# Rescheduling of weight-residual DMAs, the attention output-projection matmul order, and down-projection prefetches

A Trainium2 kernel in Tile, reviewed for correctness before it was run.

## The reference

~~~python
import math
import jax, jax.numpy as jnp
from jax import lax
import numpy as np
D_MODEL = 1024
BATCH = 1
SEQ = 512
DEPTH = 1
D_RNN = D_MODEL // 2
N_RNN_BLOCKS = 8
RNN_BLOCK = D_RNN // N_RNN_BLOCKS
CONV_WIDTH = 4
CONV_LEFT = 2
LRU_C = 8.0
N_ATTN_HEADS = 8
HEAD_DIM = 64
D_ATTN = N_ATTN_HEADS * HEAD_DIM
DILATED_PATTERNS = ((128, 1), (512, 4), (2048, 16))
Q_BLOCK = 128
N_BUCKETS = 32
MAX_DISTANCE = 1024
D_MIX = D_RNN + D_ATTN
D_IN = 2 * D_RNN + 3 * D_ATTN
D_FF = 4 * D_MODEL
EPS = 1e-6
NEG_INF = -1e30
kernel_name = "hybrid_rglru_dilated_attn_block"
def rms_norm(x, g):
    xf = x.astype(jnp.float32)
    y = xf * lax.rsqrt(jnp.mean(xf * xf, axis=-1, keepdims=True) + EPS)
    return (y * g.astype(jnp.float32)).astype(x.dtype)
def t5_bucket(rel):
    nb = N_BUCKETS // 2
    max_exact = nb // 2
    ret = jnp.where(rel > 0, nb, 0)
    n = jnp.abs(rel)
    nf = jnp.maximum(n, 1).astype(jnp.float32)
    large = max_exact + (jnp.log(nf / max_exact) / math.log(MAX_DISTANCE / max_exact)
                         * (nb - max_exact)).astype(jnp.int32)
    large = jnp.minimum(large, nb - 1)
    return ret + jnp.where(n < max_exact, n, large)
def centred_depthwise_conv(x, w, b):
    S = x.shape[1]
    xp = jnp.pad(x, ((0, 0), (CONV_LEFT, CONV_WIDTH - 1 - CONV_LEFT), (0, 0)))
    y = b
    for k in range(CONV_WIDTH):
        y = y + xp[:, k:k + S] * w[k]
    return y
def rg_lru(x, wa, ba, wx, bx, lam, reverse):
    B, S, _ = x.shape
    xb = x.reshape(B, S, N_RNN_BLOCKS, RNN_BLOCK)
    r = jax.nn.sigmoid((jnp.einsum('bsnc,ncd->bsnd', xb, wa).reshape(B, S, D_RNN) + ba).astype(jnp.float32))
    i = jax.nn.sigmoid((jnp.einsum('bsnc,ncd->bsnd', xb, wx).reshape(B, S, D_RNN) + bx).astype(jnp.float32))
    log_a = -LRU_C * jax.nn.softplus(-lam.astype(jnp.float32)) * r
    a = jnp.exp(log_a)
    b_in = jnp.sqrt(-jnp.expm1(2.0 * log_a)) * (i * x.astype(jnp.float32))
    def combine(c1, c2):
        a1, b1 = c1
        a2, b2 = c2
        return a1 * a2, a2 * b1 + b2
    _, h = lax.associative_scan(combine, (a, b_in), reverse=reverse, axis=1)
    return h
def dilated_attention(q, k, v, rel_bias):
    B, S, H, Dh = q.shape
    nb = S // Q_BLOCK
    scale = Dh ** -0.5
    pats = []
    for window, dil in DILATED_PATTERNS:
        half = window // (2 * dil)
        offs = jnp.arange(-half, half + 1, dtype=jnp.int32) * dil
        bias = rel_bias[t5_bucket(offs)].astype(jnp.float32).T
        pats.append((offs, bias))
    q_blocks = q.reshape(B, nb, Q_BLOCK, H, Dh).transpose(1, 0, 2, 3, 4)
    def one_block(args):
        qb, n = args
        pos = n * Q_BLOCK + jnp.arange(Q_BLOCK, dtype=jnp.int32)
        outs, lses = [], []
        for offs, bias in pats:
            kpos = pos[:, None] + offs[None, :]
            valid = (kpos >= 0) & (kpos < S)
            kidx = jnp.clip(kpos, 0, S - 1)
            kg = k[:, kidx]
            vg = v[:, kidx]
            logits = jnp.einsum('bqhd,bqjhd->bhqj', qb, kg).astype(jnp.float32) * scale
            logits = logits + bias[None, :, None, :]
            logits = jnp.where(valid[None, None], logits, NEG_INF)
            lse = jax.nn.logsumexp(logits, axis=-1)
            p = jnp.exp(logits - lse[..., None])
            outs.append(jnp.einsum('bhqj,bqjhd->bqhd', p.astype(v.dtype), vg).astype(jnp.float32))
            lses.append(lse)
        w = jax.nn.softmax(jnp.stack(lses, axis=0), axis=0)
        w = jnp.transpose(w, (0, 1, 3, 2))[..., None]
        o = jnp.sum(w * jnp.stack(outs, axis=0), axis=0)
        return o.astype(q.dtype)
    out = lax.map(one_block, (q_blocks, jnp.arange(nb, dtype=jnp.int32)))
    return out.transpose(1, 0, 2, 3, 4).reshape(B, S, H * Dh)
def setup_inputs(seed: int = 0) -> dict:
    key = jax.random.key(seed)
    ks = jax.random.split(key, 24)
    f32 = jnp.float32
    def nrm(k, shape, s):
        return jax.random.normal(k, shape, f32) * s
    def gain(k, shape):
        return 1.0 + 0.02 * jax.random.normal(k, shape, f32)
    def lam(k):
        u = jax.random.uniform(k, (DEPTH, D_RNN), f32, minval=0.9, maxval=0.999)
        s = u ** (1.0 / LRU_C)
        return jnp.log(s) - jnp.log1p(-s)
    return {
        "x": jax.random.normal(ks[0], (BATCH, SEQ, D_MODEL), f32),
        "attn_norm_g": gain(ks[1], (DEPTH, D_MODEL)),
        "w_in": nrm(ks[2], (DEPTH, D_MODEL, D_IN), D_MODEL ** -0.5),
        "conv_w": nrm(ks[3], (DEPTH, CONV_WIDTH, D_RNN), CONV_WIDTH ** -0.5),
        "conv_b": nrm(ks[4], (DEPTH, D_RNN), 0.01),
        "lru_wa_fwd": nrm(ks[5], (DEPTH, N_RNN_BLOCKS, RNN_BLOCK, RNN_BLOCK), RNN_BLOCK ** -0.5),
        "lru_ba_fwd": nrm(ks[6], (DEPTH, D_RNN), 0.01),
        "lru_wx_fwd": nrm(ks[7], (DEPTH, N_RNN_BLOCKS, RNN_BLOCK, RNN_BLOCK), RNN_BLOCK ** -0.5),
        "lru_bx_fwd": nrm(ks[8], (DEPTH, D_RNN), 0.01),
        "lru_lam_fwd": lam(ks[9]),
        "lru_wa_bwd": nrm(ks[10], (DEPTH, N_RNN_BLOCKS, RNN_BLOCK, RNN_BLOCK), RNN_BLOCK ** -0.5),
        "lru_ba_bwd": nrm(ks[11], (DEPTH, D_RNN), 0.01),
        "lru_wx_bwd": nrm(ks[12], (DEPTH, N_RNN_BLOCKS, RNN_BLOCK, RNN_BLOCK), RNN_BLOCK ** -0.5),
        "lru_bx_bwd": nrm(ks[13], (DEPTH, D_RNN), 0.01),
        "lru_lam_bwd": lam(ks[14]),
        "rel_bias": nrm(ks[15], (N_BUCKETS, N_ATTN_HEADS), 0.5),
        "norm_rnn_g": gain(ks[16], (DEPTH, D_RNN)),
        "norm_attn_g": gain(ks[17], (DEPTH, D_ATTN)),
        "w_out": nrm(ks[18], (DEPTH, D_MIX, D_MODEL), D_MIX ** -0.5),
        "mlp_norm_g": gain(ks[19], (DEPTH, D_MODEL)),
        "w_up": nrm(ks[20], (DEPTH, D_MODEL, D_FF), D_MODEL ** -0.5),
        "w_down": nrm(ks[21], (DEPTH, D_FF, D_MODEL), D_FF ** -0.5),
        "final_norm_g": gain(ks[22], (D_MODEL,)),
    }
def reference(x, attn_norm_g, w_in, conv_w, conv_b,
              lru_wa_fwd, lru_ba_fwd, lru_wx_fwd, lru_bx_fwd, lru_lam_fwd,
              lru_wa_bwd, lru_ba_bwd, lru_wx_bwd, lru_bx_bwd, lru_lam_bwd,
              rel_bias, norm_rnn_g, norm_attn_g, w_out,
              mlp_norm_g, w_up, w_down, final_norm_g):
    B, S, _ = x.shape
    for l in range(DEPTH):
        h = rms_norm(x, attn_norm_g[l])
        proj = h @ w_in[l]
        xr, gate, q, k, v = jnp.split(
            proj, [D_RNN, 2 * D_RNN, 2 * D_RNN + D_ATTN, 2 * D_RNN + 2 * D_ATTN], axis=-1)
        xr = centred_depthwise_conv(xr, conv_w[l], conv_b[l])
        h_f = rg_lru(xr, lru_wa_fwd[l], lru_ba_fwd[l], lru_wx_fwd[l], lru_bx_fwd[l], lru_lam_fwd[l], False)
        h_b = rg_lru(xr, lru_wa_bwd[l], lru_ba_bwd[l], lru_wx_bwd[l], lru_bx_bwd[l], lru_lam_bwd[l], True)
        y_rnn = (h_f + h_b).astype(x.dtype) * jax.nn.gelu(gate)
        qh = q.reshape(B, S, N_ATTN_HEADS, HEAD_DIM)
        kh = k.reshape(B, S, N_ATTN_HEADS, HEAD_DIM)
        vh = v.reshape(B, S, N_ATTN_HEADS, HEAD_DIM)
        y_attn = dilated_attention(qh, kh, vh, rel_bias)
        mix = jnp.concatenate([rms_norm(y_rnn, norm_rnn_g[l]), rms_norm(y_attn, norm_attn_g[l])], axis=-1)
        x = x + mix @ w_out[l]
        h = rms_norm(x, mlp_norm_g[l])
        x = x + jnp.square(jax.nn.relu(h @ w_up[l])) @ w_down[l]
    return rms_norm(x, final_norm_g)
_drawn_inputs = setup_inputs
def setup_inputs(seed=0):
    import zlib
    import numpy as np
    out = dict(_drawn_inputs(seed))
    spreads = {}
    factors = {'lru_ba_fwd': 41.056,
     'lru_bx_fwd': 31.713,
     'lru_ba_bwd': 41.651,
     'lru_bx_bwd': 30.773,
     'norm_rnn_g': 74.933,
     'norm_attn_g': 79.315,
     'mlp_norm_g': 14.172,
     'final_norm_g': 22.615}
    for name, (base, spread) in spreads.items():
        noise = np.random.default_rng([zlib.crc32(name.encode()), seed]).standard_normal(out[name].shape)
        drawn = base * np.exp(spread * noise) if base else spread * noise
        out[name] = __import__('jax').numpy.asarray(drawn.astype(out[name].dtype))
    for name, factor in factors.items():
        out[name] = (out[name] * factor).astype(out[name].dtype)
    return out
~~~

## The kernel before

This version passed the check below.

Parts that the change does not touch are left out, as marked.

~~~python
import math
from collections import deque
from contextlib import ExitStack
import numpy as np
import concourse.bass as bass
import concourse.tile as tile
from concourse import mybir
from concourse._compat import with_exitstack
from concourse.masks import make_identity
FT = mybir.dt.float32
FR = mybir.dt.float32r
AF = mybir.ActivationFunctionType
OP = mybir.AluOpType
P = 128
S = 512
D = 1024
KD = D // P
NH = 8
DH = 64
NBUCK = 32
MAXD = 1024
PATTERNS = ((128, 1), (512, 4), (2048, 16))
EPS = 1e-6
LRU_C = 8.0
NEG = -1e30
DFF = 4096
NF = DFF // P
PRE = 6
SC = (20, 21, 22, 23, 24, 25, 26, 27, 40, 41, 43, 45, 47, 49, 51, 53)
HF = NF // 2
NQ = HF // 4
TH = S // 2
NL = 3
AC = 128
VEC = {}
# ... lines 36 to 41 left out
NVEC = _o
NB3 = 3 * NBUCK + 1
STEPS = (
    "n0 n1 n2 4:11 4:t1 n3 4:t2 4:21 4:22 4:t3 8:11 8:t1 4:t4 8:t2 8:21 8:22 8:t3 12:11 12:t1 8:t4 12:t2 12:22 12:t3 12:21 12:t4",
    "0:11 0:t1 0:21 0:t2 0:22 0:t3 8:11 8:t1 0:t4 8:t2 8:21 8:22 8:t3 12:11 12:t1 8:t4 12:t2 12:21 12:22 12:t3 4:11 4:t1 12:t4 4:t2 4:22 4:t3 4:21 4:t4")
QUADS = ((4, 8, 12), (0, 8, 12, 4))
ON_ACT = {(h, f, k) for h in range(2) for f in QUADS[h] if (h, f) != (0, 4) for k in ("21", "22", "t3", "t4")}
OSEQ = ("11", "21", "s2", "s3", "s4", "s1", "22")
RSEQ = ("11", "s2", "s3", "s4", "s1", "21", "22")
# ... lines 51 to 55 left out
NEAR = 64
NW = 3 * P
CW = 2 * P
# ... lines 59 to 85 left out
def hybrid_kernel(ctx: ExitStack, tc, xw, xn, w_in, w_v, w_out, w_up, w_dn, gates, vecs, rel, onehot, fg, out):
    nc = tc.nc
    consts = ctx.enter_context(tc.tile_pool(name="consts", bufs=1))
    big = ctx.enter_context(tc.tile_pool(name="big", bufs=1))
    stream = ctx.enter_context(tc.tile_pool(name="stream", bufs=3))
    work = ctx.enter_context(tc.tile_pool(name="work", bufs=1))
    dram = ctx.enter_context(tc.tile_pool(name="dram", bufs=1, space=bass.MemoryType.DRAM))
    psum = ctx.enter_context(tc.tile_pool(name="psum", bufs=1, space=bass.MemoryType.PSUM))
# ... lines 94 to 96 left out
    NG = 48
    def g_(name, dt=FT, shape=(P, S)):
        return work.tile(list(shape), dt, name=name, tag="g", bufs=NG)
    def small(name, w):
        return work.tile([P, w], FT, name=name, tag="sm%d" % w, bufs=8)
    def ps_(name, tag):
        return psum.tile([P, S], FT, name=name, tag=tag, bufs={"pj": 4, "gs": 2, "et": 2}[tag])
    def f(t):
        return t.bitcast(FT)
    vt = consts.tile([P, NVEC], FT, name="vt")
# ... lines 107 to 109 left out
    ones = consts.tile([P, P], FT, name="ones")
    nc.vector.memset(ones, 1.0)
    epsb = consts.tile([P, 1], FT, name="epsb")
    nc.vector.memset(epsb, EPS)
    ident = consts.tile([P, P], FT, name="ident")
    make_identity(nc, ident)
    mhalf = consts.tile([P, 4], FT, name="mhalf")
    nc.gpsimd.memset(mhalf, -0.5)
    warm = consts.tile([P, 1], FT, name="warm")
# ... lines 119 to 122 left out
    def softplus_consts():
# ... lines 124 to 126 left out
        cneg = consts.tile([P, 8], FT, name="cneg")
        chalf = consts.tile([P, 8], FT, name="chalf")
# ... lines 129 to 162 left out
    chunks.extend(("o", n) for n in OSEQ)
    cu, cq, cd_ = {}, {}, []
    for h in range(2):
        for kind, f0 in up_steps(h):
# ... lines 167 to 169 left out
            else:
                cq[h, f0, kind] = len(chunks)
                chunks.append((h, kind, f0, "u"))
        cd_.append(len(chunks))
        for a, b in (("11", "s1"), ("s2", "22"), ("s3", "21")):
            for q in range(NQ):
                chunks.extend([(h, a, q), (h, b, q)])
        chunks.extend([(h, "s4", q) for q in range(NQ)])
    C_V, C_G, C_QK, C_WO, C_WA = 4, 8, 12, 20, 27
    raws, splits = {}, {}
    st = {"rc": 0}
    def ublock(h, b, f):
        return w_up[h * HF + f + {"11": 0, "12": 1, "21": 2, "22": 3}[b]]
    def source(c):
        if not isinstance(c, tuple):
            return c
        if c[0] in ("o", "r"):
            return oblock(c[1], c[0] == "o")
        return ublock(*c[:3]) if len(c) == 4 else wblock(*c)
    def oblock(b, half=1):
        return w_out[int(half), int(b[1]) - 1, int(b[0]) - 1]
    def wblock(h, b, q):
        return w_dn[h, int(b[1]) - 1, (int(b[0]) - 1) * NQ + q]
    plain = deque(i for i, c in enumerate(chunks) if c is not None and not (isinstance(c, tuple) and c[1][0] in "st"))
    def emit_dma():
        if plain:
            i = plain.popleft()
            r = stream.tile([P, 1024], FT, name="wraw", tag="wraw", bufs=3)
            nc.sync.dma_start(r, source(chunks[i]))
            raws[i] = r
    held, swap = {}, {}
    ON_DVE = (7, 8, 9)
    BY_DMA = [C_WA + OSEQ.index(w) for w in ("s2", "s3", "s4")]
    for (h, f0, kind), i in cq.items():
        if kind == "11" and (h, f0) != (0, 4):
            swap[i], swap[i + 1] = i + 1, i
    negs = {}
    def conv_neg(i, lo):
        act(lo, raws[i], AF.Copy, scale=-1.0)
        nc.gpsimd.dma_start(lo, raws[i], accum_op=OP.add)
        negs[i] = lo
    def neg_first():
        conv_neg(BY_DMA[0], work.tile([P, 1024], FR, name="tw", tag="tw", bufs=4))
    def conv_hi(i):
        if i < len(chunks):
            i = swap.get(i, i)
            hi = stream.tile([P, 1024], FR, name="whi", tag="whi", bufs=4)
            if i + 1 in BY_DMA[1:]:
                conv_neg(i + 1, stream.tile([P, 1024], FR, name="wlo", tag="wlo", bufs=4))
            splits[i] = (hi,)
            if i in BY_DMA:
                splits[i] += (negs.pop(i),)
            if i in ON_DVE:
                nc.vector.tensor_copy(hi, raws[i])
            else:
                act(hi, raws[i], AF.Copy)
    def conv_lo(i):
        if i < len(chunks):
            i = swap.get(i, i)
            r = raws.pop(i)
            if i not in BY_DMA:
                lo = stream.tile([P, 1024], FR, name="wlo", tag="wlo", bufs=4)
                nc.vector.tensor_tensor(lo, r, f(splits[i][0]), op=OP.subtract)
                splits[i] += (lo,)
            c = chunks[i]
            if isinstance(c, tuple) and c[0] in ("o", "r"):
                if c[1][0] != "s":
                    emit_dma()
                elif c == ("r", "s2"):
                    nc.gpsimd.dma_start(r, oblock("21", 0), accum_op=OP.add)
                    raws[C_WO + RSEQ.index("s4")] = r
            elif isinstance(c, tuple) and len(c) == 4:
                h, kind, f0 = c[:3]
                if kind == "t1" and cq[h, f0, "t2"] not in raws:
                    nc.gpsimd.dma_start(r, ublock(h, "22", f0), accum_op=OP.add)
                    raws[cq[h, f0, "t2"]] = r
                elif kind == "22":
                    t = raws[cq[h, f0, "t3"]]
                    nc.vector.tensor_tensor(t, t, r, op=OP.add)
                elif kind in ("t2", "21"):
                    held[kind] = r
                    if len(held) == 2:
                        t = held.pop("t2")
                        nc.vector.tensor_tensor(t, t, held.pop("21"), op=OP.add)
                        raws[cq[h, f0, "t4"]] = t
                        emit_dma()
                if kind in ("11", "22"):
                    emit_dma()
            elif isinstance(c, tuple) and c[1][0] == "s":
                nxt = {"s1": ("s2", "22"), "s2": ("s4", "21")}.get(c[1])
                if nxt:
                    nc.gpsimd.dma_start(r, wblock(c[0], nxt[1], c[2]), accum_op=OP.add)
                    raws[cd_[c[0]] + {"s2": 2 * NQ + 2 * c[2], "s4": 6 * NQ + c[2]}[nxt[0]]] = r
            else:
                emit_dma()
    def feed(c, k):
        if k == 2:
            conv_hi(c + 3)
        elif k == 4:
            conv_lo(c + 3)
    def feed_q(c, k):
        if k == 1:
            conv_hi(c + 3)
        elif k == 5:
            conv_lo(c + 3)
    def mm3(o, a, b, first, last, on=False):
        nc.tensor.matmul(o, lhsT=a[0], rhs=b[0], start=bool(first), stop=False, skip_group_check=on)
        nc.tensor.matmul(o, lhsT=a[0], rhs=b[1], start=False, stop=False, skip_group_check=on)
        nc.tensor.matmul(o, lhsT=a[1], rhs=b[0], start=False, stop=bool(last), skip_group_check=on)
    gwr = {}
    def gate_load(t):
        gwr[t] = g_("gwr", shape=(P, 4 * DH))
        nc.sync.dma_start(gwr[t], gates[t])
    h_hi = big.tile([P, KD, S], FR, name="h_hi", tag="bigA")
    h_lo = big.tile([P, KD, S], FR, name="h_lo", tag="bigB")
    XW = S + 3 * P
    xwt, w3 = [], []
    for k in range(KD):
        if 4 <= k < 7:
            xwt.append(stream.tile([P, 1024], FT, name="wraw", tag="wraw", bufs=3)[:, :XW])
        else:
            xwt.append(work.tile([P, 1024], FT, name="tw", tag="tw", bufs=4)[:, :XW])
# ... lines 292 to 294 left out
        else:
            nc.sync.dma_start(xwt[k], xw[k])
    sqx = {}
    def cvx(k):
        x, w = xwt[k][:, :S], xwt[k][:, S:]
        act(h_hi[:, k, :], x, AF.Copy, scale=vec("ag", k))
        hi, lo = g_("w3h", FR), g_("w3l", FR)
        if k == 0:
            nc.vector.tensor_copy(hi[:, :3 * P], w)
        else:
            act(hi[:, :3 * P], w, AF.Copy)
        stt(h_lo[:, k, :], x, vec("ag", k), f(h_hi)[:, k, :], op0=OP.mult, op1=OP.subtract)
        nc.vector.tensor_tensor(lo[:, :3 * P], w, f(hi)[:, :3 * P], op=OP.subtract)
        w3.append((hi, lo))
    def sq(k):
        sqx[k] = g_("sqx")
        act(sqx[k], xwt[k][:, :S], AF.Square)
    def addsq(k):
        nc.vector.tensor_tensor(sqx[0], sqx[0], sqx.pop(k), op=OP.add)
    cvx(0)
    next(spc)
    sq(0)
    next(spc)
    for k in range(1, KD):
        cvx(k)
        sq(k)
# ... lines 321 to 330 left out
    def wk(c, k):
        if c < 3:
            return tuple(t[:, c * P:(c + 1) * P] for t in w3[k])
        hi, lo = splits[c]
        return (hi[:, k * P:(k + 1) * P], lo[:, k * P:(k + 1) * P])
    def fan(t, c, n, w):
        base = t[:, c:c + 1]
        return bass.AP(tensor=base.tensor, offset=base.offset, ap=[base.ap[0]] + ([[1, n]] if n > 1 else []) + [[0, w]])
    def rows_of(cols, tag):
        pr = ps_("prow", tag)
        for tt in range(4):
            nc.tensor.transpose(pr[:, tt * P:(tt + 1) * P], cols(tt), ident)
        return pr
    def rstd_cols(ssc, n):
        v = small("rv", 4)
        nc.vector.tensor_scalar(v, ssc, 1.0 / n, EPS, op0=OP.mult, op1=OP.add)
        r = consts.tile([P, 4], FT, name="rcol_%d" % st["rc"])
        st["rc"] += 1
        nc.gpsimd.tensor_tensor(r, v, mhalf, op=OP.pow)
        return r
    def row_tile(cols, tag):
        pr = rows_of(lambda tt: fan(cols, tt, 1, P), tag)
        r = g_("rrow")
        act(r, pr, AF.Copy)
        return r
    def col_sums(ss, tag):
        pc = ps_("pcs", tag)
        for tt in range(4):
            nc.tensor.matmul(pc[:, tt:tt + 1], lhsT=ss[:, tt * P:(tt + 1) * P], rhs=ones[:, 0:1], start=True, stop=True)
        return pc[:, 0:4]
    pxr = {t: ps_("pxr", "pj") for t in range(3)}
    for k in range(KD):
        if k == KD - 1:
            rcol = rstd_cols(col_sums(sqx[0], "et"), D)
        if k < 4:
            for i, (a, b) in enumerate(((0, 0), (0, 1), (1, 0))):
                for t in range(3):
                    nc.tensor.matmul(pxr[t], lhsT=wk(t, k)[a], rhs=hk(k)[b], start=k == 0 and i == 0, stop=False)
            continue
        for t in range(3):
            mm3(pxr[t], wk(t, k), hk(k), False, k == KD - 1)
    relt = consts.tile([NB3, P], FT, name="relt")
    BCOL = (slice(0, NW), slice(NW, NW + CW))
    oht = [work.tile([NB3, S], FT, name="oht", tag="g", bufs=NG)[:, :n] for n in (NW, CW)]
    nbd = dram.tile([NH, NW + CW], FT, name="nbd")
    ohr = []
    relr = consts.tile([NB3, P], FR, name="relr")
    def bias_round(i):
        if i == 0:
            r = slice(NBUCK, 2 * NBUCK)
            nc.vector.tensor_copy(relr, relt)
            nc.vector.tensor_tensor(relr[r], relt[r], f(relr)[r], op=OP.subtract)
        t = work.tile([NB3, S], FR, name="ohr", tag="g", bufs=NG)[:, :(NW, CW)[i]]
        ohr.append(t)
        r = slice(3 * NBUCK, NB3)
        nc.vector.tensor_copy(t, oht[i])
        nc.vector.tensor_tensor(t[r], oht[i][r], f(t)[r], op=OP.subtract)
    def bias_prep():
        for i in range(2):
            n = (NW, CW)[i]
            pbz = ps_("pbias", "pj")
            nc.tensor.matmul(pbz[:, :n], lhsT=relr, rhs=ohr[i], start=True, stop=True)
            nbs = g_("nbs", shape=(NH, S))
            nc.vector.tensor_scalar(nbs[:, :n], pbz[0:NH, :n], -1.0, None, op0=OP.mult)
            nc.scalar.dma_start(nbd[:, BCOL[i]], nbs[:, :n])
    tws = {}
    def load_tw(h):
        t = g_("tb")
        o = nbd.offset + h * (NW + CW)
        near, far = t[:, :2 * P], t[:, 2 * P:2 * P + 7 * 32]
        nc.sync.dma_start(near, bass.AP(tensor=nbd.tensor, offset=o, ap=[[1, 4], [4, 32], [1, 2 * P]]))
        nc.sync.dma_start(far, bass.AP(tensor=nbd.tensor, offset=o + NW, ap=[[0, 4], [1, 32], [1, 7 * 32]]))
        tws[h] = (near, far)
    halves = (slice(0, 64), slice(64, 128))
# ... lines 405 to 424 left out
    def lru_gates(t):
        pg = [ps_("pg", "pj") for _ in range(4)]
        for j in range(2):
            for d in range(2):
                for b in range(2):
                    c = slice((2 * d + j) * DH, (2 * d + j + 1) * DH)
                    nc.tensor.matmul(pg[2 * d + j][halves[b ^ d]], lhsT=gwr[t][halves[b], c], rhs=xc[t][halves[b]], start=True, stop=True)
        for m in (0, 2, 1, 3):
            gact[t, m] = g_("ga")
# ... lines 434 to 503 left out
    def rnn_cols():
        rc[0] = rstd_cols(col_sums(ssy[0], "et"), S)
        rc[2] = consts.tile([P, 4], FT, name="nrc0")
# ... lines 507 to 564 left out
    GATES = {5: 0, 8: 1, 11: 2, 14: 3}
# ... lines 566 to 598 left out
    vb = big.tile([P, 8, S], FT, name="vs", tag="bigC")
# ... lines 600 to 694 left out
    BLOCKS = {"a": ((0, 0), (1, 1), (1, 0), (2, 1)), "b": ((2, 0), (3, 1), (0, 1), (3, 0)), "c": ((0, 2), (1, 2), (2, 2), (3, 2))}
# ... lines 696 to 742 left out
    def o_sum(n, k):
# ... lines 744 to 753 left out
        else:
            stt(o, osum["s2", k], -1.0, at[k + 2][:, tl], op0=OP.mult, op1=OP.subtract)
    def o_part(w, tt, k):
        if w in ("21", "s4"):
            c = slice((w == "s4") * TH + tt * P, (w == "s4") * TH + (tt + 1) * P)
# ... lines 759 to 838 left out
    OEND = {"11": (0, 0), "21": (0, 0), "s1": (1, 1), "22": (0, 1), "s2": (0, 1), "s3": (1, 1), "s4": (1, 0)}
# ... lines 840 to 865 left out
    def load_r(w, bs):
        t = work.tile([P, 1024], FT, name="tw", tag="tw", bufs=4)
# ... lines 868 to 892 left out
    def load_x():
        xb = big.tile([P, KD, S], FT, name="x1", tag="bigA")
# ... lines 895 to 897 left out
        ws = big.tile([P, 4, 1024], FT, name="ws", tag="bigB")
# ... lines 899 to 924 left out
    plan = {(0, 0, 0): [end(0)], (0, 0, 2): [sq_(0), add], (0, 1, 0): [end(1)],
            (0, 1, 1): [sq_(1)],
            (0, 2, 3): [add], (0, 3, 1): [scaled(0)], (0, 3, 4): [op(load_r, "s2", ("11", "12", "22"))],
            (1, 0, 1): [scaled(1)], (1, 0, 2): [end(2)], (1, 1, 1): [op(load_r, "s3", ("12", "22"))],
            (1, 1, 0): [sq_(2)], (1, 1, 2): [end(3)], (1, 1, 3): [scaled(2)], (1, 1, 4): [add],
            (1, 2, 0): [sq_(3)], (1, 2, 2): [scaled(3)], (1, 2, 4): [op(r_hi, "11")],
            (1, 3, 0): [op(r_sum, "s1")], (1, 3, 2): [op(r_lo, "11")], (1, 3, 3): [add], (1, 3, 4): [op(r_sum, "s2")] + [op(first_x, g, n) for n in range(2) for g in range(2)],
            (2, 0, 0): [op(r_hi, "s2")], (2, 0, 1): [op(load_r, "s1", ("11", "12"))], (2, 0, 2): [rnn_cols], (2, 0, 4): [op(r_sum, "s3")],
            (2, 1, 2): [op(r_lo, "s2"), op(r_hi, "s3")], (2, 1, 4): [op(r_sum, "22")],
            (2, 2, 0): [op(r_lo, "s3"), op(r_hi, 2)], (2, 2, 3): [op(r_hi, 3)], (2, 2, 4): [op(r_lo, 2)],
            (2, 3, 2): [op(r_hi, "s1")], (3, 0, 2): [op(r_hi, "22")], (3, 1, 2): [op(r_lo, 3)], (3, 2, 2): [op(r_lo, "s1")], (3, 3, 2): [op(r_lo, "22")]}
    for i in range(3):
# ... lines 937 to 940 left out
    for n in range(PRE):
        fill(1)
    assert not scans
    for key, fs in (((3, 3, 0), [(o_sum, "s3", 0), (o_sum, "s3", 1), (sum_s4,)]),
                    ((3, 3, 4), [(neg_first,)]),
                    ((4, 1, 4), [(o_sum, "s1", 0), (o_sum, "s2", 0), (o_sum, "22", 0)]),
                    ((4, 2, 0), [(o_hi, "11", 0), (o_hi, "11", 1)]),
                    ((4, 2, 1), [(o_lo, "11", 0), (o_lo, "11", 1), (o_hi2, 0)]),
                    ((4, 2, 4), [(o_his, "s3"), (o_lo2, 0)]),
                    ((4, 3, 0), [(o_los, "s3"), (act, warm, epsb, AF.Sqrt)])):
        plan[key] = [op(*a) for a in fs]
    FILL = {(3, u): (1, 1, 1, 0) for u in range(4)}
    FILL.update({(4, 0): (0, 1, 0, 0), (4, 1): (0, 1, 0, 0), (4, 2): (0, 1, 0, 1), (4, 3): (0, 0, 0, 0)})
    for i in range(5):
        for u in range(4):
# ... lines 956 to 984 left out
                att_y(i - 2)
            beside(i, u, 2)
            fill(FILL.get((i, u), (1, 1, 1, 1))[2])
            beside(i, u, 3)
            fill(FILL.get((i, u), (1, 1, 1, 1))[3])
            beside(i, u, 4)
            if i == 0:
                v_far(u)
            if u == 3 and 1 <= i < 4:
                att_av(i - 1)
    assert not plan
    def load_t(half, n, f0):
        t = work.tile([P, 1024], FT, name="tw", tag="tw", bufs=4)
        nc.sync.dma_start(t, ublock(half, "12", f0))
        for b in {"t1": ("11",), "t2": ("11", "22"), "t3": ()}[n]:
            nc.gpsimd.dma_start(t, ublock(half, b, f0), accum_op=OP.add)
        raws[cq[half, f0, n]] = t
    hb, hm, po = {}, {}, {}
    def wo_m(w, tt, k):
        b, tag = {"21": ("c", "pj"), "s1": ("b", "gs"), "22": ("b", "gs")}.get(w, ("a", "et"))
        new = w in ("11", "21", "s1")
        if new and tt == 0 and k == 0:
            po[b] = [ps_("pwo", tag) for _ in range(2)]
        hi, lo = splits[C_WA + OSEQ.index(w)]
        sl = slice(k * S, (k + 1) * S)
        mm3(po[b][tt], o_part(w, tt, k), (hi[:, sl], lo[:, sl]), k == 0 and new, k == 1, True)
    def wo_x(w, tt):
        b = {"21": "c", "s1": "b", "22": "b"}.get(w, "a")
        i, n = OEND[w]
        g = 2 * i + tt
        if w in ("s4", "21", "s1", "22"):
            x1n[g, n] = g_("x1n")
        stt(x1n.get((g, n), x1[g, n]), po[b][tt], (nrc if n else rc[1])[:, g:g + 1], x1[g, n], op0=OP.mult, op1=OP.add)
    def h2_t(k, tag):
        if not hb:
            hb["h"] = big.tile([P, KD, S], FR, name="h2h", tag="bigB")
            hb["l"] = big.tile([P, KD, S], FR, name="h2l", tag="bigC")
        pt = ps_("pxt", tag)
        n, j = k // 4, k % 4
        for tt in range(4):
            nc.tensor.transpose(pt[:, tt * P:(tt + 1) * P], x1n[tt, n][:, j * P:(j + 1) * P], ident)
        act(hb["h"][:, k, :], pt, AF.Copy, scale=vec("mg", k))
        hm[k] = g_("hm")
        act(hm[k], pt, AF.Copy, scale=vec("mg", k))
    def h2_l(k):
        nc.vector.tensor_tensor(hb["l"][:, k, :], hm[k], f(hb["h"])[:, k, :], op=OP.subtract)
    att_av(3)
    att_y(3)
    o_hi2(1)
    o_sum("s1", 1)
    o_sum("s2", 1)
    o_his("s2")
    o_sum("22", 1)
    o_lo2(1)
    fill(5)
    cs = col_sums(ssy[1], "gs")
    rc[1] = consts.tile([P, 4], FT, name="rc1")
    act(rc[1], cs, AF.Sqrt, scale=1.0 / S, bias=epsb)
    nc.vector.reciprocal(rc[1], rc[1])
    nrc = consts.tile([P, 4], FT, name="nrc")
    nc.vector.tensor_scalar(nrc, rc[1], -1.0, None, op0=OP.mult)
    o_los("s2")
    o_his("s1")
    fill(len(fillers))
    o_his("22")
    def cv(j):
        return {0: lambda: conv_hi(C_WA + j), 3: lambda: conv_lo(C_WA + j)}
    BES = {w: cv(i + 3) for i, w in enumerate(OSEQ)}
    BES["21"].update({1: lambda: o_los("s1")})
    BES["s2"].update({1: lambda: o_los("22")})
    BES["s1"].update({1: lambda: h2_t(0, "pj"), 2: lambda: h2_t(1, "pj"), 3: lambda: (conv_lo(C_WA + 8), h2_l(0))})
    BES["22"].update({1: lambda: h2_t(2, "pj"), 2: lambda: (h2_t(3, "pj"), conv_lo(C_WA + 9)), 3: lambda: (h2_l(1), h2_l(2), h2_l(3))})
    for w in OSEQ:
        for i in range(4):
            tt, k = i // 2, i % 2
            wo_m(w, tt, k)
            if k == 1:
                wo_x(w, tt)
            if i in BES[w]:
                BES[w][i]()
        if w in ("s3", "s4", "s1"):
            load_t(0, {"s3": "t1", "s4": "t2", "s1": "t3"}[w], 4)
    h2h, h2l = hb["h"], hb["l"]
    ssn = {}
    r2 = {}
    def x1_sq(tt, n):
        s = small("ssn", 1)
        scr = g_("scr")
        act(scr, x1n[tt, n], AF.Square, accum_out=s)
        ssn[tt, n] = s
        if n == 1:
            r = consts.tile([P, 1], FT, name="r2_%d" % tt)
            nc.vector.tensor_tensor(r, ssn[tt, 0], s, op=OP.add)
            nc.vector.tensor_scalar(r, r, 1.0 / D, EPS, op0=OP.mult, op1=OP.add)
# ... lines 1079 to 1083 left out
    def up_pair(q):
        p = q % (HF // 4)
        if q < HF // 4 or not all((x, t) in rb_done for x in (p, q) for t in range(2)):
            if q >= HF // 4 or not all((p + HF // 4, t) in rb_done for t in range(2)):
                return
            q = p + HF // 4
        for n in ("s1", "s2", "s3", "22"):
            opa[n, p] = g_("as")
        a11, a21, a12, a22 = rb[p, 0], rb.pop((p, 1)), rb[q, 0], rb[q, 1]
        e, s2, s3, s4 = [opa[n, p] for n in ("s1", "s2", "s3", "22")]
        def end():
            stt(s4, s2, -1.0, a12, op0=OP.mult, op1=OP.subtract)
            opdone.add(p)
        opq.append(lambda: nc.vector.tensor_tensor(e, a22, a21, op=OP.subtract))
        opq.append(lambda: stt(s2, a11, -1.0, e, op0=OP.mult, op1=OP.subtract))
        opq.append(lambda: nc.vector.tensor_tensor(s3, a11, a21, op=OP.subtract))
        opq.append(end)
    opq = deque()
# ... lines 1102 to 1105 left out
    def up_evac(ff, p):
        q, c = ff // 2, slice((ff % 2) * TH, (ff % 2 + 1) * TH)
        for t in range(2):
            if (q, t) not in rb:
                rb[q, t] = g_("a")
            act(rb[q, t][:, c], p[:, t * TH:(t + 1) * TH], AF.Relu)
# ... lines 1112 to 1116 left out
    SUMS = ("t1", "t2", "t3", "22")
    hsd = [dram.tile([P, 1024], FT, name="hsd%d" % i) for i in range(4)]
    hsum, hsp = {}, {}
    left, right = slice(0, TH), slice(TH, S)
    def h_sums(k):
# ... lines 1122 to 1125 left out
        a, b = hm.pop(k), hm.pop(k + 4)
        e, s2, s3, s4 = [hsum[n, m][:, c] for n in SUMS]
        nc.vector.tensor_tensor(e, b[:, right], a[:, right], op=OP.subtract)
        stt(s2, a[:, left], -1.0, e, op0=OP.mult, op1=OP.subtract)
        nc.vector.tensor_tensor(s3, a[:, left], a[:, right], op=OP.subtract)
        stt(s4, b[:, left], -1.0, s2, op0=OP.mult, op1=OP.subtract)
        if k % 2:
            for i, n in enumerate(SUMS):
                nc.sync.dma_start(hsd[i][:, m * S:(m + 1) * S], hsum[n, m])
    HSEQ = [(n, m) for n in ("t1", "t2", "22", "t3") for m in range(2)]
    HJ = 20
    def h_load(i):
        n, m = HSEQ[i]
        if i == 6:
            st["hs"] = big.tile([P, 2, S], FT, name="hs", tag="bigA")
# ... lines 1141 to 1187 left out
    def a_parts(w, q):
        return {"11": lambda: rb[q, 0], "21": lambda: rb[q + HF // 4, 0], "s4": lambda: rb[q + HF // 4, 1]}.get(w, lambda: opa[w, q])()
    def a_hi(w, q):
        if w == "s1":
            t = work.tile([P, 1024], FR, name="tw", tag="tw", bufs=4)
            hi, lo = t[:, :S], t[:, S:]
        else:
            hi, lo = g_("ah", FR), g_("al", FR)
        act(hi, a_parts(w, q), AF.Copy)
        opsplit[w, q] = (hi, lo)
    def a_lo(w, q):
        hi, lo = opsplit[w, q]
        nc.vector.tensor_tensor(lo, a_parts(w, q), f(hi), op=OP.subtract)
        if w in ("s1", "s2", "s3", "22"):
            del opa[w, q]
        elif w == "11":
# ... lines 1204 to 1250 left out
        nc.vector.tensor_scalar(o1[:, :AC], xf[tt][:, :AC], r, None, op0=OP.mult)
        nc.sync.dma_start(rows[:, S:S + AC], o1[:, :AC])
    def fin_other(tt):
        fin_half(tt, 1)
        if tt == 3:
            act(sso[3, 1], sso[3, 1], AF.Identity, scale=1.0 / D, bias=epsb)
        xf[tt] = g_("xf")
        nc.vector.tensor_tensor(xf[tt], x1n[tt, 1], fgt[1], op=OP.mult)
    def load_s1(half, ts, qs=range(NQ)):
        for q in qs:
            t = ts[:, q, :]
            nc.sync.dma_start(t, wblock(half, "11", q))
            nc.gpsimd.dma_start(t, wblock(half, "12", q), accum_op=OP.add)
            raws[cd_[half] + 2 * q + 1] = t
    def load_s3(half, q):
        t = work.tile([P, 1024], FT, name="tw", tag="tw", bufs=4)
        nc.sync.dma_start(t, wblock(half, "12", q))
        raws[cd_[half] + 4 * NQ + 2 * q] = t
    def sum_s3(half, q):
        nc.gpsimd.dma_start(raws[cd_[half] + 4 * NQ + 2 * q], wblock(half, "22", q), accum_op=OP.add)
    ts = None
    nr2 = {}
    for half in range(2):
        c0, cd = cu.get((half, 0)), cd_[half]
        rb_done.clear()
        opdone.clear()
        seq = chunks[cd:cd + 7 * NQ]
        todo = deque((w, q) for _, w, q in seq)
        start = 0
        if half == 0:
            start = 3
            pu = [ps_("pu", "pj") for _ in range(start)]
            for k in range(KD):
                if k == 1:
                    for j in range(4, 8):
                        h2_t(j, "et" if j < 6 else "gs")
                        h2_l(j)
                for i in range(start):
                    mm3(pu[i], wk(c0 + i, k), h2k(k), k == 0, k == KD - 1)
                    if i == 0:
                        feed(c0, k)
# ... lines 1292 to 1305 left out
        def scale_neg():
            nonlocal ts
            ts = big.tile([P, NQ, 1024], FT, name="ts", tag="bigA")
            for tt in range(4):
                nr2[tt] = consts.tile([P, 1], FT, name="nr2_%d" % tt)
                nc.vector.tensor_scalar(nr2[tt], r2[tt], -1.0, None, op0=OP.mult)
        def next_a():
            if todo and todo[0][1] in ready:
                a_hi(*todo[0])
                a_lo(*todo.popleft())
        def up_tile(ff, late=()):
            p = ps_("pu", "pj")
            c = cu[half, ff]
            for k in range(KD):
                mm3(p, wk(c, k), h2k(k), k == 0, k == KD - 1)
                feed(c, k)
                if (ff, k) in late:
                    late[ff, k]()
                if k in (1, 3, 5, 7):
                    op_next()
# ... lines 1326 to 1328 left out
        banks, keeps = {}, {}
        def up_step(kind, f0, late):
            bank, keep = banks.setdefault(f0, {}), keeps.setdefault(f0, {})
            x = {"t1": "c", "22": "c", "21": "b"}.get(kind, "a")
            if x not in bank:
                bank[x] = ps_("pu", {"a": "pj" if (half, f0) == (1, 0) else "gs", "b": "pj", "c": "et"}[x])
            c = cq[half, f0, kind]
            hi, lo = splits[c]
            for n in range(8):
                e, k = n // 4, n % 4
                sl = slice(n * P, (n + 1) * P)
                mm3(bank[x][:, e * TH:(e + 1) * TH], (hi[:, sl], lo[:, sl]), h_part(kind, k),
                    n == 0 and kind in ("11", "t1", "21"), n == 7, True)
                feed(c, n)
                if n == 3 and pend_sq and pend_sq[0][0] < st["step"] - 1:
                    pend_sq.popleft()[1]()
                if (f0, kind, n) in late:
                    late[f0, kind, n]()
                if n in (5, 7):
                    op_next()
# ... lines 1349 to 1358 left out
        def load_1(q):
            def run():
                nonlocal ts
                if half == 1 and q == 0:
                    ts = big.tile([P, NQ, 1024], FT, name="ts", tag="bigA")
# ... lines 1364 to 1379 left out
        else:
            late[12, "t3", 4], late[4, "11", 4], late[4, "t2", 1], late[4, "t2", 7] = [load_1(q) for q in range(4)]
        for kind, f0 in up_steps(half)[start:]:
            ready = set(opdone)
            st["step"] = st.get("step", 0) + 1
            if kind == "n":
                up_tile(f0, late)
            else:
                up_step(kind, f0, late)
        while pend_sq:
            pend_sq.popleft()[1]()
# ... lines 1391 to 1395 left out
        def evac(w, tt, p):
# ... lines 1397 to 1402 left out
            elif w == "22":
                add(p, 0, tt, 1)
            elif w == "s3":
                add(p, 1, tt, 1)
            elif w == "21":
                add(p, 0, tt, 0)
            else:
                add(p, 1, tt, 0)
        def dmm(j, dst, tt, k2, c=slice(0, S), new=False):
            _, w, q = seq[j]
            hi, lo = splits[cd + j]
            sl = slice(k2 * S + c.start, k2 * S + c.stop)
            ah, al = opsplit[w, q]
            tsl = slice(k2 * TH + tt * P, k2 * TH + (tt + 1) * P)
            mm3(dst[tt][:, c], (ah[:, tsl], al[:, tsl]), (hi[:, sl], lo[:, sl]), new or q == 0 and k2 == 0 and w in ("11", "s1", "21"), q == NQ - 1 and k2 == 1, True)
        def dfeed(j, m):
            if m == 0:
# ... lines 1420 to 1426 left out
        S3_AT = {5: (0, 1), 6: (2,), 7: (3,)}
        dtag = {"11": "gs", "s1": "et", "21": "pj"}
        dst = {}
        assert len(todo) <= 25
        for j in range(7 * NQ):
            _, w, q = seq[j]
            if q == 0:
                if w in dtag:
                    dst[w] = [ps_("pd", dtag[w]) for _ in range(2)]
                else:
                    dst[w] = dst["s1" if w == "22" else "11"]
            if w == "s4" and half == 1:
                break
            for tt in range(2):
                for k2 in range(2):
                    dmm(j, dst[w], tt, k2)
                    dfeed(j, 2 * tt + k2)
                if q == NQ - 1:
                    evac(w, tt, dst[w][tt])
            if w == "s1":
                del opsplit[w, q]
                load_s3(half, q)
            if j in S3_AT:
                for x in S3_AT[j]:
                    sum_s3(half, x)
            if half == 0 and j == 16:
                load_t(1, "t1", 0)
            if half == 0 and j == 22:
                load_t(1, "t3", 0)
            if half == 0 and j >= HJ:
                h_load(j - HJ)
            if half == 0 and j >= HJ + 2:
                h_hi(*HSEQ[j - HJ - 2])
                h_lo(*HSEQ[j - HJ - 2])
            if half == 1 and j in (4 * NQ, 4 * NQ + 1):
                fin_other(j - 4 * NQ)
            if half == 1 and j == 2 * NQ:
                fgt = [g_("fgt") for _ in range(2)]
                for n in range(2):
                    nc.sync.dma_start(fgt[n], bass.AP(tensor=fg.tensor, offset=fg.offset + n * S, ap=[[0, P], [1, S]]))
        if half == 1:
            b = 6 * NQ
            for j in range(b, b + NQ):
                for k2 in range(2):
                    dmm(j, dst["s4"], 0, k2)
                    dfeed(j, 2 + k2)
                if j == b:
                    conv_hi(cd + b + 3)
                    conv_lo(cd + b + 3)
                    fin_other(2)
                if j == b + 1:
                    fin_half(0, 0)
                    fin_r(0)
                if j == b + 2:
                    fin_half(1, 0)
                    fin(0)
                    fin_r(1)
                    fin_other(3)
            evac("s4", 0, dst["s4"][0])
            fin_half(2, 0)
            fin(1)
            fin_r(2)
            fin(2)
            ks = [(j, k2) for j in range(b, b + NQ) for k2 in range(2)]
            for j, k2 in ks[:-NL]:
                dmm(j, dst["s4"], 1, k2)
            for j, k2 in ks[-NL:]:
                dmm(j, dst["s4"], 1, k2, left)
            pr = ps_("pd", "pj")
            for j, k2 in ks[-NL:]:
                dmm(j, [None, pr], 1, k2, right, (j, k2) == ks[-NL])
            bl = fin_left(3, dst["s4"][1])
            fin_right(3, pr, bl)
def kernel(**inputs):
# ... lines 1501 to 1508 left out
    wi = a["w_in"][0]
    xT = a["x"][0].T.reshape(KD, P, S)
    arrs["xw"] = cont(np.concatenate([xT, wi[:, :3 * P].reshape(KD, P, 3 * P)], axis=2))
    arrs["xn"] = cont(a["x"][0].reshape(4, P, 2, S).transpose(0, 2, 1, 3).reshape(8, P, S))
    arrs["w_in"] = cont(wi[:, :2048].reshape(KD, P, 16, P).transpose(2, 1, 0, 3).reshape(16, P, 1024))
    arrs["w_v"] = cont(wi[:, 2048:].reshape(4, 2, P, S).transpose(0, 2, 1, 3).reshape(4, P, 1024))
    arrs["w_out"] = cont(a["w_out"][0].reshape(2, 2, 2, P, 2, S).transpose(0, 4, 1, 3, 2, 5).reshape(2, 2, 2, P, 1024))
    arrs["w_up"] = cont(a["w_up"][0].reshape(KD, P, NF, P).transpose(2, 1, 0, 3).reshape(NF, P, 1024))
    for h in range(2):
        for f in QUADS[h]:
# ... lines 1519 to 1535 left out
    arrs["fg"] = cont(a["final_norm_g"].reshape(1, D))
    nc = _bacc.Bacc("TRN2", target_bir_lowering=False, num_devices=1)
    feed, args = {}, []
    for n, arr in arrs.items():
        feed["in_%s_dram" % n] = arr
        args.append(nc.dram_tensor("in_%s_dram" % n, arr.shape, mybir.dt.from_np(arr.dtype),
                                   kind="ExternalInput").ap())
    args.append(nc.dram_tensor("out_0_dram", (S, D), FT, kind="ExternalOutput").ap())
# ... lines 1544 to 1548 left out
~~~

## The change

The change moves work off the critical path without altering the arithmetic. The DMA-made residual of output-projection chunk "s3" is started earlier through `neg_next`. For "s2", "s3" and "s4" the matmuls that read the residual are issued after those that read only the rounded weights. The column sums of the first norm move behind one matmul group, the half-1 "s4" weight sums move from `conv_lo` to steps 15 to 18 of the down projection, and the final gain is loaded at step 0 instead of step 8.

~~~diff
--- before.py
+++ after.py
@@ -209,14 +209,16 @@
         nc.gpsimd.dma_start(lo, raws[i], accum_op=OP.add)
         negs[i] = lo
     def neg_first():
         conv_neg(BY_DMA[0], work.tile([P, 1024], FR, name="tw", tag="tw", bufs=4))
+    def neg_next(i):
+        conv_neg(i, stream.tile([P, 1024], FR, name="wlo", tag="wlo", bufs=4))
     def conv_hi(i):
         if i < len(chunks):
             i = swap.get(i, i)
             hi = stream.tile([P, 1024], FR, name="whi", tag="whi", bufs=4)
-            if i + 1 in BY_DMA[1:]:
-                conv_neg(i + 1, stream.tile([P, 1024], FR, name="wlo", tag="wlo", bufs=4))
+            if i + 1 == BY_DMA[2]:
+                neg_next(i + 1)
             splits[i] = (hi,)
             if i in BY_DMA:
                 splits[i] += (negs.pop(i),)
             if i in ON_DVE:
@@ -257,10 +259,11 @@
                     emit_dma()
             elif isinstance(c, tuple) and c[1][0] == "s":
                 nxt = {"s1": ("s2", "22"), "s2": ("s4", "21")}.get(c[1])
                 if nxt:
-                    nc.gpsimd.dma_start(r, wblock(c[0], nxt[1], c[2]), accum_op=OP.add)
                     raws[cd_[c[0]] + {"s2": 2 * NQ + 2 * c[2], "s4": 6 * NQ + c[2]}[nxt[0]]] = r
+                    if (c[0], c[1]) != (1, "s2"):
+                        nc.gpsimd.dma_start(r, wblock(c[0], nxt[1], c[2]), accum_op=OP.add)
             else:
                 emit_dma()
     def feed(c, k):
         if k == 2:
@@ -359,17 +362,17 @@
             nc.tensor.matmul(pc[:, tt:tt + 1], lhsT=ss[:, tt * P:(tt + 1) * P], rhs=ones[:, 0:1], start=True, stop=True)
         return pc[:, 0:4]
     pxr = {t: ps_("pxr", "pj") for t in range(3)}
     for k in range(KD):
-        if k == KD - 1:
-            rcol = rstd_cols(col_sums(sqx[0], "et"), D)
         if k < 4:
             for i, (a, b) in enumerate(((0, 0), (0, 1), (1, 0))):
                 for t in range(3):
                     nc.tensor.matmul(pxr[t], lhsT=wk(t, k)[a], rhs=hk(k)[b], start=k == 0 and i == 0, stop=False)
             continue
         for t in range(3):
             mm3(pxr[t], wk(t, k), hk(k), False, k == KD - 1)
+            if k == KD - 1 and t == 0:
+                rcol = rstd_cols(col_sums(sqx[0], "et"), D)
     relt = consts.tile([NB3, P], FT, name="relt")
     BCOL = (slice(0, NW), slice(NW, NW + CW))
     oht = [work.tile([NB3, S], FT, name="oht", tag="g", bufs=NG)[:, :n] for n in (NW, CW)]
     nbd = dram.tile([NH, NW + CW], FT, name="nbd")
@@ -999,16 +1002,25 @@
         for b in {"t1": ("11",), "t2": ("11", "22"), "t3": ()}[n]:
             nc.gpsimd.dma_start(t, ublock(half, b, f0), accum_op=OP.add)
         raws[cq[half, f0, n]] = t
     hb, hm, po = {}, {}, {}
-    def wo_m(w, tt, k):
+    def wo_m(w, tt, k, late=False):
         b, tag = {"21": ("c", "pj"), "s1": ("b", "gs"), "22": ("b", "gs")}.get(w, ("a", "et"))
         new = w in ("11", "21", "s1")
         if new and tt == 0 and k == 0:
             po[b] = [ps_("pwo", tag) for _ in range(2)]
         hi, lo = splits[C_WA + OSEQ.index(w)]
         sl = slice(k * S, (k + 1) * S)
-        mm3(po[b][tt], o_part(w, tt, k), (hi[:, sl], lo[:, sl]), k == 0 and new, k == 1, True)
+        if not late:
+            mm3(po[b][tt], o_part(w, tt, k), (hi[:, sl], lo[:, sl]), k == 0 and new, k == 1, True)
+            return
+        oh, ol = o_part(w, tt, k)
+        for x in (oh, ol):
+            nc.tensor.matmul(po[b][tt], lhsT=x, rhs=hi[:, sl], start=False, stop=False, skip_group_check=True)
+        if k == 1:
+            for k2 in range(2):
+                nc.tensor.matmul(po[b][tt], lhsT=o_part(w, tt, k2)[0], rhs=lo[:, k2 * S:(k2 + 1) * S],
+                                 start=False, stop=k2 == 1, skip_group_check=True)
     def wo_x(w, tt):
         b = {"21": "c", "s1": "b", "22": "b"}.get(w, "a")
         i, n = OEND[w]
         g = 2 * i + tt
@@ -1032,8 +1044,9 @@
     att_y(3)
     o_hi2(1)
     o_sum("s1", 1)
     o_sum("s2", 1)
+    neg_next(BY_DMA[1])
     o_his("s2")
     o_sum("22", 1)
     o_lo2(1)
     fill(5)
@@ -1056,9 +1069,9 @@
     BES["22"].update({1: lambda: h2_t(2, "pj"), 2: lambda: (h2_t(3, "pj"), conv_lo(C_WA + 9)), 3: lambda: (h2_l(1), h2_l(2), h2_l(3))})
     for w in OSEQ:
         for i in range(4):
             tt, k = i // 2, i % 2
-            wo_m(w, tt, k)
+            wo_m(w, tt, k, w in ("s2", "s3", "s4"))
             if k == 1:
                 wo_x(w, tt)
             if i in BES[w]:
                 BES[w][i]()
@@ -1265,8 +1278,10 @@
     def load_s3(half, q):
         t = work.tile([P, 1024], FT, name="tw", tag="tw", bufs=4)
         nc.sync.dma_start(t, wblock(half, "12", q))
         raws[cd_[half] + 4 * NQ + 2 * q] = t
+    def sum_s4d(q):
+        nc.gpsimd.dma_start(raws[cd_[1] + 6 * NQ + q], wblock(1, "21", q), accum_op=OP.add)
     def sum_s3(half, q):
         nc.gpsimd.dma_start(raws[cd_[half] + 4 * NQ + 2 * q], wblock(half, "22", q), accum_op=OP.add)
     ts = None
     nr2 = {}
@@ -1459,9 +1474,11 @@
                 h_hi(*HSEQ[j - HJ - 2])
                 h_lo(*HSEQ[j - HJ - 2])
             if half == 1 and j in (4 * NQ, 4 * NQ + 1):
                 fin_other(j - 4 * NQ)
-            if half == 1 and j == 2 * NQ:
+            if half == 1 and 15 <= j < 15 + NQ:
+                sum_s4d(j - 15)
+            if half == 1 and j == 0:
                 fgt = [g_("fgt") for _ in range(2)]
                 for n in range(2):
                     nc.sync.dma_start(fgt[n], bass.AP(tensor=fg.tensor, offset=fg.offset + n * S, ap=[[0, P], [1, S]]))
         if half == 1:
~~~

## The check

The check is the build for the chip, then a run in the instruction-level simulator with its race detector on. The run must end, and the outputs must be finite and agree with the reference within bounds. The ways it can end:

A. it passes
B. a data race: two accesses to the same memory (SBUF, PSUM or DRAM) that nothing orders, a PSUM bank conflict among them
C. a semaphore race: a wait that different increments can meet, or an increment or clear that is not ordered with a wait and can change what the wait sees
D. deadlock or hang: instructions wait on each other for ever, whether the build finds the cycle, the simulator stops, or the run times out
E. NaN or inf turns up in an output or on the way
F. wrong values: finite, but they differ from the reference by more than the check allows
G. a read of memory that was never written or still holds another tile's data, or an access out of bounds
H. the build refuses the kernel: no space, an operand or instruction that the hardware rules do not allow, or a check of the builder such as low-precision accumulation
I. the chip stops the program with an error

## The review, before the run

**Residual tiles (`wlo`, 4 slots).** This place deserves the least trust. `BY_DMA` is [29, 30, 31]. Chunk 29 comes from `neg_first` in a `tw` tile. Chunk 30 now comes from `neg_next(BY_DMA[1])` before `fill(5)`. Chunk 31 comes from `conv_hi(30)`, through `i + 1 == BY_DMA[2]`. Each entry of `negs` is made once, before the `conv_hi` that pops it. `conv_hi(30)` runs in `BES["11"]`, after all fills.

The tile of chunk 30 now holds a slot from before `fill(5)` until the "s3" matmuls. That leaves three slots for lo 24..28, the tile of 31, and lo 32. Up to five tiles may be wanted at once if a prefetch falls in the middle of a chunk.

That is a wait, not a cycle. Each older holder lo(c) is released by chunk c's matmuls, which need only hi(c) and lo(c), both earlier in write order. After lo 28 the holders are 30, 26, 27 and 28. The tile of 31 gets its slot when 26 is consumed, and lo 32 follows 27 or 28. Chunk 30 itself needs no later `wlo` tile except that of 31, which `conv_hi(30)` writes ahead of hi 30.

`raws[30]` must exist at the new call. The visible code suggests that the four "o" sums sit in `ws`, filled around `load_x`. `neg_first` already reads `raws[29]` at (3,3,4), and no load of an "o" sum is visible between there and the new call. The loading lines are hidden, so a small doubt stays.

**`wo_m` with `late`.** For each tt, the k=0 and k=1 calls issue oh·hi and ol·hi. At k=1 the loop over `k2` adds oh·lo for both k. That makes six matmuls, the same products as two `mm3` calls. The slices `k2 * S:(k2 + 1) * S` match `sl`.

None of the late chunks is in `new`, so `start=False` continues the group that "11" opened in `po["a"]`. The Trainium skill's PSUM page says that a matmul without the first flag adds where the written bit is set, which holds here. The stop falls on the last matmul. `wo_x` still runs only after k=1, so it sees the full sum. `o_part` is called more often, but `wo_m` already called it once per tt for the same k, so a destructive read is unlikely.

**Deferred s4 sums.** NQ is 4. In half 1, s2 chunks are at j = 8, 10, 12, 14 and are converted three steps ahead, at j = 5, 7, 9, 11. `raws[24+q]` is therefore set before `sum_s4d(q)` at j = 15+q. The s4 chunks are converted at j = 21..24, six steps after each sum and each before its own first matmul.

The operand `wblock(1, "21", q)` is the one used before, and the guard skips exactly (1, "s2"), so nothing is added twice. The Trainium skill's DMA page warns that an accumulating DMA reads its destination and writes it later. Here earlier readers and the later conversion touch the same tile `r`, so Tile orders them.

**`fgt` at j == 0 (tag "g", 48 slots).** At the start of the half-1 down loop there are 8 `x1n` tiles. At most 25 sources remain, by `assert len(todo) <= 25`. Two split "11" operands take 4 more, since s1 splits use `tw`. That is about 37, one or two more for the next conversion, and 2 for `fgt`: about 41 of 48. Extra splits ahead cost one each. The count then falls by about one per step. `fgt` is first read at j = 16 or later.

**`rcol`.** It is still computed once, at k = 7 and t = 0, in an "et" bank separate from the "pj" banks of the open groups. `sqx[0]` is complete before this loop, as it was for the old position.

**Numerics.** Only the fp32 summation order of three chunks changes. The rounding of `hi` and the residuals is unchanged.

**Semaphores.** All are made by Tile, and no manual wait or increment is added.

Chances: A 87%, B 2%, C 1%, D 4%, E 1%, F 2%, G 1%, H 2%, I 0%.

Forecast: A

## The result

The version passed the check. It also gave the right result on a Trainium2 chip.

## Which parts matter

Each of these was run through the same check:

- the change without its part at lines 217 to 263 (from `if i + 1 in BY_DMA[1:]:`) of the kernel before: gave wrong values ("output 0 (1, 512, 1024): relative error 1.936e-01 (under 2e-2 is asked for); farthest at (0, 279, 357): -92.88114929199219 for -57.36577606201172")
- the change without its part at lines 1269 to 1463 (from `def sum_s3(half, q):`) of the kernel before: gave wrong values ("output 0 (1, 512, 1024): relative error 2.393e-01 (under 2e-2 is asked for); farthest at (0, 279, 357): -6.399145126342773 for -57.36577606201172")

## Why

The s4 weights of half 1 are the place the runs decide. In `conv_lo` the guard `if (c[0], c[1]) != (1, "s2"):` skips one addition, and `sum_s4d(q)` makes it up with the same operand, `wblock(1, "21", q)`. With the part at lines 217 to 263 left out, `conv_lo` adds the block and `sum_s4d` adds it again. With the part at lines 1269 to 1463 left out, the guard skips it and nothing adds it. Both runs gave wrong values.

Both were farthest off at (0, 279, 357), in opposite directions from -57.37: -92.88 with the block added twice, -6.40 with it missing. Row 279 is 256 + 23 and column 357 is below 512. That is the second token half, first row tile, first column half, which fits `add(p, 1, tt, 0)` in `evac` if its arguments have that meaning; the body of `add` is not shown.

The run without lines 217 to 263 also makes the residual of chunk 30 twice, once in `neg_next(BY_DMA[1])` and once in `conv_hi(29)`. By the code both tiles hold the same values, so the double addition explains the error. No run separates the two. The part at lines 1269 to 1463 ends at the `fgt` condition, so the run without it also loads `fgt` at `j == 2 * NQ`, as the passing version before did.

The timing of the s4 sums holds by count. NQ is 4, so s2 chunks stand at j = 8, 10, 12, 14. With conversion three steps ahead, they are read at j = 5, 7, 9, 11. At each of these, `raws[...] = r` is set under key `cd_[1] + 24 + q`.

`if half == 1 and 15 <= j < 15 + NQ:` gives j = 15 to 18. The s4 chunks are converted from j = 21. Each accumulating DMA therefore follows the last s2 read of its bytes and precedes the s4 read, all on views of one tile, so Tile orders them. A call before the s2 `conv_lo` would find no entry in `raws` under that key, since that `conv_lo` sets it. A call between the s4 `conv_hi` and `conv_lo` would leave `hi` without the block, and a later one would find the entry popped (none of these was run).

The residual tiles hold because each entry of `negs` is made once: chunk 29 by `neg_first`, 30 by `neg_next`, 31 by `conv_hi(30)` through `if i + 1 == BY_DMA[2]:`. Chunk 30 takes one of four `wlo` slots early. The other three go back as the matmuls of earlier chunks run, and those need no later `wlo` tile. The pass shows that `raws[30]` existed and was written at the new call, and that no slot cycle arose.

The late matmul order issues oh·hi and ol·hi per k, and at k == 1 both oh·lo products. These are the same six products as two `mm3` calls. All use `start=False` on `po["a"]`, which "11" opened, so they add to the running sum. `wo_x` runs only after k == 1. Starting the group again in "s2" would have dropped the "11" sum (not run).

`rcol` is still computed once, at k = 7 and t == 0. Its `start=True` matmuls go to an "et" bank, apart from the open groups in "pj".

`fgt` at j = 0 takes two "g" slots eight steps sooner. The estimate is about 41 of 48.

The runs do not settle how close `wlo` and "g" come to full, or whether the late order, the `rcol` move or the `fgt` move could each be dropped alone without effect.

## On a chip

This version also gave the right result on a Trainium2 chip, so nothing is open for the run that was made. More generally, the Trainium skill's DMA page says that nothing holds the destination bytes between an accumulating DMA's read and its write. The new sums therefore rest on the waits that Tile builds from the tile accesses.

## The review in hindsight

The forecast was right. The deciding step was "the guard skips exactly (1, "s2"), so nothing is added twice", together with the count that puts each sum after the s2 conversion and before the s4 conversion. The two runs with a part left out confirm that pairing: one extra addition or one missing addition each gives wrong values.

The review placed least trust in the four `wlo` slots and closed that by showing that every older holder is released by matmuls needing only earlier tiles, and that chunk 30 needs no later `wlo` tile except that of 31. The pass agrees, but no run probes how near those slots come to full. The doubt it left about `raws[30]` is settled by the pass, since the build needs that entry.

One small gap: "are converted three steps ahead" is stated as fact, while the body of `dfeed` is left out. The visible support is `conv_hi(cd + b + 3)` at `j == b`, which the review did not quote.

## What to carry to other kernels

When an accumulating addition moves from one place to another, check that the old place skips exactly the cases the new place covers. Here one addition too many and one too few both gave finite but wrong output. Then count the trips: the addition must come after the last read of the old value and before the first read of the new one.
